# A change to a kernel

A Trainium2 kernel in Tile for eight cores. Each change is traced through the code before it is run; then its result is given, and at the end why.

## The inputs

From the reference program:

~~~python
D_MODEL = 4096
BATCH = 1
SEQ = 512
DEPTH = 1
N_MIXERS = 2
HEAD_DIM = 64
N_Q_HEADS = D_MODEL // HEAD_DIM
N_KV_HEADS = N_Q_HEADS // 8
GROUP = N_Q_HEADS // N_KV_HEADS
ATTN_INNER = N_Q_HEADS * HEAD_DIM
KV_DIM = N_KV_HEADS * HEAD_DIM
ATTN_IN_COLS = 2 * ATTN_INNER + 2 * KV_DIM
WINDOW = 128
BLOCK = 128
CONV_INNER = D_MODEL
CONV_WIDTH = 31
CONV_IN_COLS = 3 * CONV_INNER
N_ATTN_LAYERS = (DEPTH + N_MIXERS - 1) // N_MIXERS
N_CONV_LAYERS = DEPTH // N_MIXERS
EPS = 1e-5
kernel_name = "hybrid_swa_sink_conformer_conv"
_drawn_inputs = setup_float32
def setup_float32(seed: int = 0) -> dict:
    key = jax.random.key(0)
    ks = jax.random.split(key, 18)
    nrm = jax.random.normal
    NA, NC = N_ATTN_LAYERS, N_CONV_LAYERS
    return {
        "x": nrm(ks[0], (BATCH, SEQ, D_MODEL), jnp.float32),
        "norm_g": 1.0 + 0.01 * nrm(ks[1], (DEPTH, D_MODEL), jnp.float32),
        "attn_w_in": nrm(ks[2], (NA, D_MODEL, ATTN_IN_COLS), jnp.float32) * D_MODEL ** -0.5,
        "attn_b_in": 0.01 * nrm(ks[3], (NA, ATTN_IN_COLS), jnp.float32),
        "attn_sinks": 0.5 * nrm(ks[4], (NA, N_Q_HEADS), jnp.float32),
        "attn_w_out": nrm(ks[5], (NA, ATTN_INNER, D_MODEL), jnp.float32) * ATTN_INNER ** -0.5,
        "attn_b_out": 0.01 * nrm(ks[6], (NA, D_MODEL), jnp.float32),
        "conv_w_in": nrm(ks[7], (NC, D_MODEL, CONV_IN_COLS), jnp.float32) * D_MODEL ** -0.5,
        "conv_b_in": 0.01 * nrm(ks[8], (NC, CONV_IN_COLS), jnp.float32),
        "conv_dw_w": nrm(ks[9], (NC, CONV_WIDTH, CONV_INNER), jnp.float32) * CONV_WIDTH ** -0.5,
        "conv_dw_b": 0.01 * nrm(ks[10], (NC, CONV_INNER), jnp.float32),
        "conv_ln_g": 1.0 + 0.01 * nrm(ks[11], (NC, CONV_INNER), jnp.float32),
        "conv_ln_b": 0.01 * nrm(ks[12], (NC, CONV_INNER), jnp.float32),
        "conv_w_out": nrm(ks[13], (NC, CONV_INNER, D_MODEL), jnp.float32) * CONV_INNER ** -0.5,
        "conv_b_out": 0.01 * nrm(ks[14], (NC, D_MODEL), jnp.float32),
        "final_g": 1.0 + 0.01 * nrm(ks[15], (D_MODEL,), jnp.float32),
    }
def setup_float32(seed=0):
    import zlib
    import numpy as np
    out = dict(_drawn_inputs(seed))
    spreads = {}
    factors = {'norm_g': 8.0,
     'attn_b_in': 8.0,
     'attn_sinks': 64.0,
     'attn_b_out': 200.0,
     'final_g': 180.856}
    for name, (base, spread) in spreads.items():
        noise = np.random.default_rng([zlib.crc32(name.encode()), seed]).standard_normal(out[name].shape)
        drawn = base * np.exp(spread * noise) if base else spread * noise
        out[name] = __import__('jax').numpy.asarray(drawn.astype(out[name].dtype))
    for name, factor in factors.items():
        out[name] = (out[name] * factor).astype(out[name].dtype)
    return out
def setup_inputs():
    return {k: jnp.asarray(v).astype(jnp.bfloat16) for k, v in setup_float32(0).items()}
~~~

## The kernel

This version passes the check below.

~~~python
from concourse import bass, mybir
from concourse.replica_groups import PhysicalAddress, get_dma_mask_from_physical, logical_to_physical_core_id
BF = mybir.dt.bfloat16
F16 = mybir.dt.float16
F32 = mybir.dt.float32
ALU = mybir.AluOpType
ACTF = mybir.ActivationFunctionType
AX = mybir.AxisListType
PSUM = bass.MemoryType.PSUM
ALL8 = ("core_a", "core_b", "hbm")
GROUPS = [list(range(8))]
EPS = 1e-5
D = 4096
NEG = -1.0e30
XSCALE = 2.0 ** -6
def _root_route(arm):
    first = arm.logical - arm.logical % 8
    root = PhysicalAddress.from_phys(logical_to_physical_core_id(first))
    masks = [get_dma_mask_from_physical(logical_to_physical_core_id(first + r), root.phys) for r in range(8)]
    return root, masks
def input_shard_spec():
    return {
        "attn_sinks": (None, ALL8),
        "attn_w_out": (None, None, ALL8),
        "attn_b_out": (None, ALL8),
        "final_g": (ALL8,),
    }
def kernel(tc, ins, outs):
    nc = tc.nc
    x = ins["x"][0]
    w_in = ins["attn_w_in"][0]
    b_in = ins["attn_b_in"][0]
    w_out = ins["attn_w_out"][0]
    b_out = ins["attn_b_out"]
    sinks = ins["attn_sinks"]
    norm_g = ins["norm_g"]
    final_g = ins["final_g"]
    out = outs[0]
    pid_act = nc.scalar.partition_id()
    wv = w_in.rearrange("(k p) c -> p k c", p=128)
    wo = w_out.rearrange("(k p) c -> p k c", p=128)
    from contextlib import ExitStack
    with ExitStack() as es:
        const = es.enter_context(tc.sbuf_pool(name="const", bufs=1))
        big = es.enter_context(tc.sbuf_pool(name="big", bufs=1))
        wpool = es.enter_context(tc.sbuf_pool(name="wpool", bufs=16))
        sqp = es.enter_context(tc.sbuf_pool(name="sqp", bufs=1))
        xgp = es.enter_context(tc.sbuf_pool(name="xgp", bufs=1))
        kvp = es.enter_context(tc.sbuf_pool(name="kvp", bufs=1))
        small = es.enter_context(tc.sbuf_pool(name="small", bufs=4))
        work = es.enter_context(tc.sbuf_pool(name="work", bufs=2))
        accp = es.enter_context(tc.psum_pool(name="accp", bufs=5))
        sp = es.enter_context(tc.psum_pool(name="sp", bufs=2))
        ptp = es.enter_context(tc.psum_pool(name="ptp", bufs=1))
        es.enter_context(tc.manual_schedule(engines={mybir.EngineType.PE}))
        warm = const.tile([128, 512], BF, name="warm")
        nc.vector.memset(warm[:], 0.0)
        warm_ps = ptp.tile([128, 512], F32, name="pt_ps")
        for _ in range(8):
            nc.tensor.matmul(warm_ps[:], lhsT=warm[:, 0:128], rhs=warm[:], start=True, stop=True)
        xg = xgp.tile([128, 32, 512], F16, name="xg", offset=0)
        wkv = kvp.tile([128, 32, 128], BF, name="wkv", offset=0)
        def load_kv(k0, k1, eng, pid):
            eng.dma_start(wkv[:, k0:k1, 0:64], wv[:, k0:k1, bass.ds(pid * 64 + 4096, 64)])
            eng.dma_start(wkv[:, k0:k1, 64:128], wv[:, k0:k1, bass.ds(pid * 64 + 4608, 64)])
        def load_w(g, base, eng, pid, splits=((0, 4),)):
            t = wpool.tile([128, 4, 512], BF, name="w")
            for a, b in splits:
                eng.dma_start(t[:, a:b, :], wv[:, 4 * g + a:4 * g + b, bass.ds(pid * 512 + base, 512)])
            return t
        wQ = []
        load_kv(0, 4, nc.scalar, pid_act)
        wQ.append(load_w(0, 0, nc.scalar, pid_act, ((0, 1), (1, 4))))
        gT_b = const.tile([128, 1, 32], BF, name="gT_b")
        nc.sync.dma_start_transpose(gT_b[:], norm_g[0].rearrange("(k p) -> k p", p=128))
        gT = const.tile([128, 32], F32, name="gT")
        nc.vector.tensor_scalar(gT[:], gT_b[:, 0, :], XSCALE, None, ALU.mult)
        sq_acc = sqp.tile([128, 2, 512], F32, name="sq_acc", offset=0)
        kgroups = [(0, 1), (1, 2), (2, 4)] + [(4 * i, 4 * i + 4) for i in range(1, 8)]
        pid = None
        nsq = 0
        with tc.sbuf_pool(name="stage", bufs=3) as stage:
            for gi, (k0, k1) in enumerate(kgroups):
                n = k1 - k0
                xt = stage.tile([128, 4, 512], BF, name="xt")
                nc.sync.dma_start_transpose(xt[:, 0:n, :], x[:, 128 * k0:128 * k1])
                for k in range(k0, k1):
                    nc.vector.tensor_scalar(xg[:, k, :], xt[:, k - k0, :], gT[:, k:k + 1], None, ALU.mult)
                if k0 < 2:
                    nc.scalar.activation(sq_acc[:, k0:k1, :], xt[:, 0:n, :], ACTF.Square)
                else:
                    for a in range(0, n, 2):
                        sq = sqp.tile([128, 2, 512], F32, name=f"sq{nsq % 3}", offset=4096 * (1 + nsq % 3))
                        nsq += 1
                        nc.scalar.activation(sq[:], xt[:, a:a + 2, :], ACTF.Square)
                        nc.vector.tensor_tensor(sq_acc[:], sq_acc[:], sq[:], ALU.add)
                if k0 == 2:
                    pid = nc.sync.partition_id()
                    load_kv(4, 12, nc.sync, pid)
                elif k0 >= 4:
                    wQ.append(load_w(k0 // 4, 0, nc.sync, pid))
                    if k0 == 8:
                        load_kv(12, 32, nc.sync, pid)
        wZ = [load_w(g, 5120, nc.sync, pid) for g in range(8)]
        attn = es.enter_context(tc.sbuf_pool(name="attn", bufs=2))
        pid_g = nc.gpsimd.partition_id()
        bq_b = const.tile([128, 9], BF, name="bq_b")
        bias = const.tile([128, 9], F32, name="bias")
        bv = b_in.rearrange("(c p) -> p c", p=128)
        with nc.allow_non_contiguous_dma("per-partition biases"):
            nc.gpsimd.dma_start(bq_b[:, 0:4], bv[:, bass.ds(pid_g * 4, 4)])
            nc.gpsimd.dma_start(bq_b[:, 4:8], bv[:, bass.ds(pid_g * 4 + 40, 4)])
            bk = b_in.unsqueeze(1)
            nc.gpsimd.dma_start(bq_b[0:64, 8:9], bk[bass.ds(pid_g * 64 + 4096, 64), :])
            nc.gpsimd.dma_start(bq_b[64:128, 8:9], bk[bass.ds(pid_g * 64 + 4608, 64), :])
        sink_b = const.tile([128, 8], BF, name="sink_b")
        nc.gpsimd.dma_start(sink_b[:], sinks.broadcast_to([128, 8]))
        ident_f = const.tile([128, 128], F32, name="ident_f")
        nc.gpsimd.memset(ident_f[:], 0.0)
        nc.gpsimd.affine_select(out=ident_f[:], in_=ident_f[:], compare_op=ALU.not_equal, fill=1.0, base=0,
                                pattern=[[-1, 128]], channel_multiplier=1)
        ident_b = const.tile([128, 128], BF, name="ident_b")
        nc.gpsimd.tensor_copy(ident_b[:], ident_f[:])
        ones_b = const.tile([128, 128], BF, name="ones_b")
        nc.gpsimd.memset(ones_b[:], 1.0)
        eps_x = const.tile([128, 1], F32, name="eps_x")
        nc.gpsimd.memset(eps_x[:], EPS * XSCALE * XSCALE)
        eps_o = const.tile([128, 1], F32, name="eps_o")
        nc.gpsimd.memset(eps_o[:], EPS)
        mask = const.tile([128, 256], F32, name="mask")
        nc.gpsimd.memset(mask[:], 0.0)
        nc.gpsimd.affine_select(out=mask[:], in_=mask[:], compare_op=ALU.is_gt, fill=NEG, base=0,
                                pattern=[[1, 256]], channel_multiplier=-1)
        nc.gpsimd.affine_select(out=mask[:], in_=mask[:], compare_op=ALU.is_ge, fill=NEG, base=128,
                                pattern=[[-1, 256]], channel_multiplier=1)
        nc.gpsimd.tensor_copy(bias[:], bq_b[:])
        halfb = const.tile([128, 4], F32, name="halfb")
        nc.gpsimd.tensor_scalar(halfb[:], bias[:, 4:8], 0.5, None, ALU.mult)
        sink_f = const.tile([128, 8], F32, name="sink_f")
        nc.gpsimd.tensor_copy(sink_f[:], sink_b[:])
        kz = const.tile([128, 2, 512], F16, name="kz")
        nc.gpsimd.memset(kz[:], 0.0)
        vz = const.tile([128, 2, 4, 128], BF, name="vz")
        nc.gpsimd.memset(vz[:], 0.0)
        accA = [accp.tile([128, 512], F32, name="acc") for _ in range(5)]
        def mm_a(c, k):
            w = wkv[:, k, :] if c == 0 else wQ[k // 4][:, k % 4, 128 * (c - 1):128 * c]
            nc.tensor.matmul(accA[c][:], lhsT=w, rhs=xg[:, k, :], start=(k == 0), stop=(k == 31))
        KSEQ = 28
        for k in range(KSEQ):
            for c in range(5):
                mm_a(c, k)
        for k in range(KSEQ, 32):
            mm_a(0, k)
        sq1 = work.tile([128, 512], F32, name="t")
        nc.vector.tensor_tensor(sq1[:], sq_acc[:, 0, :], sq_acc[:, 1, :], ALU.add)
        sqh = work.tile([128, 512], BF, name="th")
        nc.vector.tensor_copy(sqh[:], sq1[:])
        sql = work.tile([128, 512], BF, name="th")
        nc.vector.tensor_tensor(sql[:], sq1[:], sqh[:], ALU.subtract)
        ssum_ps = ptp.tile([128, 512], F32, name="pt_ps")
        nc.tensor.matmul(ssum_ps[:], lhsT=ones_b[:], rhs=sqh[:], start=True, stop=False)
        nc.tensor.matmul(ssum_ps[:], lhsT=ones_b[:], rhs=sql[:], start=False, stop=True)
        std = work.tile([128, 512], F32, name="zb")
        nc.scalar.activation(std[:], ssum_ps[:], ACTF.Sqrt, bias=eps_x[:], scale=XSCALE * XSCALE / D)
        rstd_bc = const.tile([128, 512], F32, name="rstd_bc")
        nc.vector.reciprocal(rstd_bc[:], std[:])
        for c in range(1, 5):
            for k in range(KSEQ, 32):
                mm_a(c, k)
        qT = const.tile([128, 4, 512], F16, name="qT")
        kvT = const.tile([128, 512], BF, name="kvT")
        gate = const.tile([128, 4, 512], BF, name="gate")
        def scaled(ps):
            t = work.tile([128, 512], F32, name="t")
            nc.vector.tensor_tensor(t[:], ps[:], rstd_bc[:], ALU.mult)
            return t
        def evac_k():
            t = scaled(accA[0])
            nc.vector.tensor_scalar(kz[0:64, 0, :], t[0:64, :], bias[0:64, 8:9], None, ALU.add)
            nc.scalar.activation(kvT[:], t[:], ACTF.Identity, bias=bias[:, 8:9])
            nc.vector.tensor_copy(kz[64:128, 1, :], kz[0:64, 0, :])
        def evac_v():
            v_ps = ptp.tile([128, 4, 128], BF, name="pt_ps")
            for j in range(4):
                nc.tensor.transpose(v_ps[:, j, :], kvT[:, 128 * j:128 * j + 128], ident_b[:])
            nc.vector.tensor_copy(vz[:, 0, :, 0:64], v_ps[:, :, 64:128])
            nc.scalar.copy(vz[:, 1, :, 64:128], v_ps[:, :, 64:128])
        def evac_q(c):
            t = scaled(accA[1 + c])
            nc.scalar.activation(qT[:, c, :], t[:], ACTF.Identity, bias=bias[:, c:c + 1])
        z_ps, o_ps, att = {}, {}, {}
        def z_mm(c, k):
            if k == 0:
                z_ps[c] = accp.tile([128, 512], F32, name="acc")
            nc.tensor.matmul(z_ps[c][:], lhsT=wZ[k // 4][:, k % 4, 128 * c:128 * c + 128], rhs=xg[:, k, :],
                             start=(k == 0), stop=(k == 31))
        def z_gate(c):
            t = scaled(z_ps[c])
            th = work.tile([128, 512], BF, name="th")
            nc.scalar.activation(th[:], t[:], ACTF.Tanh, bias=halfb[:, c:c + 1], scale=0.5)
            zb = work.tile([128, 512], F32, name="zb")
            nc.gpsimd.tensor_scalar(zb[:], t[:], bias[:, 4 + c:5 + c], 0.5, ALU.add, ALU.mult)
            nc.vector.scalar_tensor_tensor(gate[:, c, :], th[:], 1.0, zb[:], ALU.add, ALU.mult)
        def scores(c, i):
            if i == 0:
                m = small.tile([128, 4, 2], F32, name="m")
                s_sb = attn.tile([128, 4, 2, 256], F32, name="s_sb")
                att[c] = m, s_sb
            m, s_sb = att[c]
            w = 128 if i == 0 else 256
            s_ps = sp.tile([128, 2, 256], F32, name="s_ps")
            nc.tensor.matmul(s_ps[:, :, 0:w], lhsT=qT[:, c, 128 * i:128 * i + 128],
                             rhs=kz[:, :, 128 * (i + 1) - w:128 * (i + 1)], start=True, stop=True)
            for h in range(2):
                nc.vector.tensor_tensor_reduce(
                    out=s_sb[:, i, h, 0:w], in0=s_ps[:, h, 0:w], in1=mask[:, 256 - w:256], scale=0.125,
                    scalar=sink_f[:, 2 * c + h:2 * c + h + 1], op0=ALU.add, op1=ALU.max, accum_out=m[:, i, h:h + 1])
        def softmax(c):
            m, s_sb = att[c]
            nm = small.tile([128, 4, 2], F32, name="nm")
            nc.vector.tensor_scalar(nm[:], m[:], -1.0, None, ALU.mult)
            es_ = small.tile([128, 4, 2], F32, name="es")
            nc.vector.tensor_tensor(es_[:], nm[:], sink_f[:, 2 * c:2 * c + 2].unsqueeze(1).broadcast_to([128, 4, 2]), ALU.add)
            nc.scalar.activation(es_[:], es_[:], ACTF.Exp)
            den = small.tile([128, 4, 2], F32, name="den")
            p = attn.tile([128, 4, 2, 256], BF, name="p")
            for h in range(2):
                for i in range(4):
                    w = 128 if i == 0 else 256
                    nc.scalar.activation(p[:, i, h, 0:w], s_sb[:, i, h, 0:w], ACTF.Exp, bias=nm[:, i, h:h + 1],
                                         accum_out=den[:, i, h:h + 1])
            rd = small.tile([128, 4, 2], F32, name="rd")
            for h in range(2):
                nc.vector.tensor_tensor(rd[:, :, h], den[:, :, h], es_[:, :, h], ALU.add)
                nc.vector.reciprocal(rd[:, :, h], rd[:, :, h])
                for i in range(4):
                    w = 128 if i == 0 else 256
                    nc.vector.tensor_scalar(p[:, i, h, 0:w], p[:, i, h, 0:w], rd[:, i, h:h + 1], None, ALU.mult)
            att[c] = p, []
        def transposed(c, h):
            p, pts = att[c]
            pt_ps = ptp.tile([128, 7, 128], BF, name="pt_ps")
            n = 0
            for i in range(4):
                for b in range(1 if i == 0 else 2):
                    nc.tensor.transpose(pt_ps[:, n, :], p[:, i, h, 128 * b:128 * b + 128], ident_b[:])
                    n += 1
            pt = attn.tile([128, 7, 128], BF, name=f"pt{h}")
            nc.scalar.copy(pt[:], pt_ps[:])
            pts.append(pt)
        def weighted(c):
            p, pts = att[c]
            o_ps[c] = accp.tile([128, 512], F32, name="acc")
            for i in range(4):
                parts = [(h, kb, 0 if i == 0 else 2 * i - 1 + (kb - i + 1)) for h in range(2)
                         for kb in range(max(i - 1, 0), i + 1)]
                for j, (h, kb, n) in enumerate(parts):
                    nc.tensor.matmul(o_ps[c][:, 128 * i:128 * i + 128], lhsT=vz[:, h, kb, :], rhs=pts[h][:, n, :],
                                     start=(j == 0), stop=(j == len(parts) - 1))
        every = [big.tile([128, 8, 1024], BF, name="every0"), sqp.tile([128, 8, 1024], BF, name="every1", offset=0)]
        mine = [big.tile([128, 1024], BF, name=f"mine{i}") for i in range(2)]
        def gated(c):
            nc.vector.tensor_tensor(mine[c // 2][:, 512 * (c % 2):512 * (c % 2) + 512], o_ps[c][:], gate[:, c, :], ALU.mult)
        def exchange(i):
            with tc.collective(replica_groups=GROUPS, shared_outs=[every[i][:]], sems=1) as cc:
                (recv,) = cc.sems
                inc = cc.remote_dma_broadcast_einops(every[i][:], mine[i][:], remote_sem=recv, repeat="R p f -> S p R f")
                cc.wait_inc(recv, inc, acquire=[every[i][:]])
        plan = {}
        def at(pos, fn, *args):
            plan.setdefault(pos, []).append((fn, args))
        evac_k()
        evac_q(0)
        at(4, evac_v)
        for c in range(4):
            base = 6 + 26 * c
            if c < 3:
                at(base, evac_q, c + 1)
            for i in range(4):
                at(base + 3 * i, scores, c, i)
            at(base + 9, softmax, c)
            at(base + 30, transposed, c, 0)
            at(base + 36, transposed, c, 1)
            at(base + 44, weighted, c)
            at(32 * c + 32, z_gate, c)
            at(base + 44, gated, c)
        at(6 + 26 + 44, exchange, 0)
        for n in range(129):
            for fn, args in plan.pop(n, ()):
                fn(*args)
            if n < 128:
                z_mm(n // 32, n % 32)
        assert not plan
        exchange(1)
        wO = []
        for r in range(8):
            t = wpool.tile([128, 4, 512], BF, name="w")
            nc.sync.dma_start(t[:], wo[:, 4 * r:4 * r + 4, :])
            wO.append(t)
        resid_b = const.tile([128, 4, 512], BF, name="resid_b")
        nc.sync.dma_start(resid_b[:], x.rearrange("(t p) c -> p t c", p=128)[:, :, bass.ds(pid * 512, 512)])
        bo_b = const.tile([128, 512], BF, name="bo_b")
        nc.sync.dma_start(bo_b[:], b_out.broadcast_to([128, 512]))
        fg_b = const.tile([128, 512], BF, name="fg_b")
        nc.sync.dma_start(fg_b[:], final_g[:].unsqueeze(0).broadcast_to([128, 512]))
        resid = kvp.tile([128, 4, 512], F32, name="resid", offset=0)
        for t in range(4):
            nc.gpsimd.tensor_tensor(resid[:, t, :], resid_b[:, t, :], bo_b[:], ALU.add)
        accO = [accp.tile([128, 512], F32, name="acc") for _ in range(4)]
        for t in range(4):
            for r in range(8):
                for j in range(2):
                    nc.tensor.matmul(accO[t][:], lhsT=every[0][:, r, 512 * j + 128 * t:512 * j + 128 * t + 128],
                                     rhs=wO[r][:, j, :], start=(r == 0 and j == 0), stop=False)
        got = [xgp.tile([128, 8, 257], F32, name=f"got{t}", offset=t * 8224) for t in range(4)]
        for t in range(4):
            nc.gpsimd.memset(got[t][:], 0.0)
        es.enter_context(tc.manual_schedule(engines={mybir.EngineType.DVE, mybir.EngineType.Activation}))
        cc = es.enter_context(tc.collective(replica_groups=GROUPS, shared_outs=[g[:] for g in got], sems=4))
        def produce(t):
            for r in range(8):
                for j in range(2):
                    nc.tensor.matmul(accO[t][:], lhsT=every[1][:, r, 512 * j + 128 * t:512 * j + 128 * t + 128],
                                     rhs=wO[r][:, 2 + j, :], start=False, stop=(r == 7 and j == 1))
            res = work.tile([128, 512], F32, name="t")
            nc.vector.tensor_tensor(res[:], accO[t][:], resid[:, t, :], ALU.add)
            send = work.tile([128, 512], F32, name="zb")[:, 0:257]
            sqo = work.tile([128, 512], BF, name="th")
            nc.scalar.activation(sqo[:], res[:], ACTF.Square, accum_out=send[:, 256:257])
            nc.vector.tensor_tensor(send[:, 0:256].bitcast(BF), res[:], fg_b[:], ALU.mult)
            for arm in tc.SwitchCoreId([mybir.EngineType.Pool], n=128):
                root, masks = _root_route(arm)
                rank = arm.logical % 8
                cc.remote_dma(got[t][:, rank, :], send, remote_sem=cc.sems[t], pid=root.pnc, routing_id=root.rid,
                              dma_engine_mask=masks[rank])
                if rank == 0:
                    cc.wait_inc(cc.sems[t], sum(m.bit_count() for m in masks), acquire=[got[t][:]])
        def normalise(t):
            ss = small.tile([128, 1], F32, name="ss")
            nc.vector.tensor_reduce(ss[:], got[t][:, :, 256:257].rearrange("p r o -> p (r o)"), AX.X, ALU.add)
            sd = small.tile([128, 1], F32, name="sd")
            nc.scalar.activation(sd[:], ss[:], ACTF.Sqrt, bias=eps_o[:], scale=1.0 / D)
            rs = small.tile([128, 1], F32, name="rs")
            nc.vector.reciprocal(rs[:], sd[:])
            gb = got[t][:].bitcast(BF)
            nc.vector.tensor_scalar(gb[:, 0:6, 0:512], gb[:, 0:6, 0:512], rs[:], None, ALU.mult)
            nc.scalar.activation(gb[:, 6:8, 0:512], gb[:, 6:8, 0:512], ACTF.Copy, scale=rs[:])
            nc.sync.dma_start(out[0, 128 * t:128 * t + 128, :].rearrange("p (r c) -> p r c", r=8), gb[:, :, 0:512])
        for t in range(4):
            produce(t)
            if t > 0:
                normalise(t - 1)
        normalise(3)
~~~

## The check

Each version is built for the chip and then run in the instruction-level simulator with its race detector on. The run must end, and the outputs must be finite and agree with the reference within bounds. A version can fail by a data race, a semaphore race, a deadlock, NaN or inf, wrong values, a read of memory that it has not written, or a refusal by the build. The simulator fills memory that was never written with NaN and refuses most reads of bytes that still belong to an earlier tile. Tile gives a tile its slot at its first write; tiles of one tag take their slots in the order in which the code first writes them, while other ready work may be reordered; a deadlock over slots is found when the kernel is built.

## Change 1, to the kernel above

~~~diff
--- before.py
+++ after.py
@@ -63,27 +63,30 @@
         def load_kv(k0, k1, eng, pid):
             eng.dma_start(wkv[:, k0:k1, 0:64], wv[:, k0:k1, bass.ds(pid * 64 + 4096, 64)])
             eng.dma_start(wkv[:, k0:k1, 64:128], wv[:, k0:k1, bass.ds(pid * 64 + 4608, 64)])
-        def load_w(g, base, eng, pid, splits=((0, 4),)):
-            t = wpool.tile([128, 4, 512], BF, name="w")
-            for a, b in splits:
-                eng.dma_start(t[:, a:b, :], wv[:, 4 * g + a:4 * g + b, bass.ds(pid * 512 + base, 512)])
-            return t
-        wQ = []
+        wQ = [None] * 8
+        def new_w():
+            return wpool.tile([128, 4, 512], BF, name="w")
+        def load_w(t, g, base, eng, pid, a=0, b=4):
+            eng.dma_start(t[:, a:b, :], wv[:, 4 * g + a:4 * g + b, bass.ds(pid * 512 + base, 512)])
+        wQ[0], wQ[1] = new_w(), new_w()
+        load_w(wQ[0], 0, 0, nc.scalar, pid_act, 0, 1)
         load_kv(0, 4, nc.scalar, pid_act)
-        wQ.append(load_w(0, 0, nc.scalar, pid_act, ((0, 1), (1, 4))))
+        load_w(wQ[0], 0, 0, nc.scalar, pid_act, 1, 4)
+        load_kv(4, 12, nc.scalar, pid_act)
+        load_w(wQ[1], 1, 0, nc.scalar, pid_act)
         gT_b = const.tile([128, 1, 32], BF, name="gT_b")
-        nc.sync.dma_start_transpose(gT_b[:], norm_g[0].rearrange("(k p) -> k p", p=128))
         gT = const.tile([128, 32], F32, name="gT")
-        nc.vector.tensor_scalar(gT[:], gT_b[:, 0, :], XSCALE, None, ALU.mult)
         sq_acc = sqp.tile([128, 2, 512], F32, name="sq_acc", offset=0)
-        kgroups = [(0, 1), (1, 2), (2, 4)] + [(4 * i, 4 * i + 4) for i in range(1, 8)]
         pid = None
         nsq = 0
-        with tc.sbuf_pool(name="stage", bufs=3) as stage:
-            for gi, (k0, k1) in enumerate(kgroups):
+        with tc.sbuf_pool(name="stage", bufs=4) as stage:
+            for k0, k1 in [(0, 1), (1, 2), (2, 4)] + [(4 * i, 4 * i + 4) for i in range(1, 8)]:
                 n = k1 - k0
                 xt = stage.tile([128, 4, 512], BF, name="xt")
                 nc.sync.dma_start_transpose(xt[:, 0:n, :], x[:, 128 * k0:128 * k1])
+                if k0 == 0:
+                    nc.sync.dma_start_transpose(gT_b[:], norm_g[0].rearrange("(k p) -> k p", p=128))
+                    nc.vector.tensor_scalar(gT[:], gT_b[:, 0, :], XSCALE, None, ALU.mult)
                 for k in range(k0, k1):
                     nc.vector.tensor_scalar(xg[:, k, :], xt[:, k - k0, :], gT[:, k:k + 1], None, ALU.mult)
                 if k0 < 2:
@@ -94,14 +97,24 @@
                         nsq += 1
                         nc.scalar.activation(sq[:], xt[:, a:a + 2, :], ACTF.Square)
                         nc.vector.tensor_tensor(sq_acc[:], sq_acc[:], sq[:], ALU.add)
-                if k0 == 2:
+                if k0 == 4:
                     pid = nc.sync.partition_id()
-                    load_kv(4, 12, nc.sync, pid)
-                elif k0 >= 4:
-                    wQ.append(load_w(k0 // 4, 0, nc.sync, pid))
-                    if k0 == 8:
-                        load_kv(12, 32, nc.sync, pid)
-        wZ = [load_w(g, 5120, nc.sync, pid) for g in range(8)]
+                if k0 == 12:
+                    load_kv(12, 20, nc.sync, pid)
+                if k0 == 24:
+                    load_kv(20, 32, nc.sync, pid)
+                if k0 >= 8:
+                    g = k0 // 4 if k0 < 24 else 0
+                    if g:
+                        wQ[g] = new_w()
+                        load_w(wQ[g], g, 0, nc.sync, pid)
+        for g in (6, 7):
+            wQ[g] = new_w()
+            load_w(wQ[g], g, 0, nc.sync, pid)
+        wZ = []
+        for g in range(8):
+            wZ.append(new_w())
+            load_w(wZ[g], g, 5120, nc.sync, pid)
         attn = es.enter_context(tc.sbuf_pool(name="attn", bufs=2))
         pid_g = nc.gpsimd.partition_id()
         bq_b = const.tile([128, 9], BF, name="bq_b")
@@ -121,6 +134,7 @@
                                 pattern=[[-1, 128]], channel_multiplier=1)
         ident_b = const.tile([128, 128], BF, name="ident_b")
         nc.gpsimd.tensor_copy(ident_b[:], ident_f[:])
+        tiny = const.tile([128, 1], F32, name="tiny")
         ones_b = const.tile([128, 128], BF, name="ones_b")
         nc.gpsimd.memset(ones_b[:], 1.0)
         eps_x = const.tile([128, 1], F32, name="eps_x")
@@ -146,12 +160,11 @@
         def mm_a(c, k):
             w = wkv[:, k, :] if c == 0 else wQ[k // 4][:, k % 4, 128 * (c - 1):128 * c]
             nc.tensor.matmul(accA[c][:], lhsT=w, rhs=xg[:, k, :], start=(k == 0), stop=(k == 31))
-        KSEQ = 28
-        for k in range(KSEQ):
+        KSUM, KSEQ = 26, 28
+        for k in range(KSUM):
             for c in range(5):
                 mm_a(c, k)
-        for k in range(KSEQ, 32):
-            mm_a(0, k)
+        nc.scalar.activation(tiny[:], eps_x[:], ACTF.Sqrt)
         sq1 = work.tile([128, 512], F32, name="t")
         nc.vector.tensor_tensor(sq1[:], sq_acc[:, 0, :], sq_acc[:, 1, :], ALU.add)
         sqh = work.tile([128, 512], BF, name="th")
@@ -165,7 +178,10 @@
         nc.scalar.activation(std[:], ssum_ps[:], ACTF.Sqrt, bias=eps_x[:], scale=XSCALE * XSCALE / D)
         rstd_bc = const.tile([128, 512], F32, name="rstd_bc")
         nc.vector.reciprocal(rstd_bc[:], std[:])
-        for c in range(1, 5):
+        for k in range(KSUM, KSEQ):
+            for c in range(5):
+                mm_a(c, k)
+        for c in range(5):
             for k in range(KSEQ, 32):
                 mm_a(c, k)
         qT = const.tile([128, 4, 512], F16, name="qT")
@@ -274,18 +290,18 @@
         evac_q(0)
         at(4, evac_v)
         for c in range(4):
-            base = 6 + 26 * c
+            base = 2 + 26 * c
             if c < 3:
                 at(base, evac_q, c + 1)
             for i in range(4):
                 at(base + 3 * i, scores, c, i)
             at(base + 9, softmax, c)
-            at(base + 30, transposed, c, 0)
-            at(base + 36, transposed, c, 1)
-            at(base + 44, weighted, c)
+            at(base + 32, transposed, c, 0)
+            at(base + 38, transposed, c, 1)
+            at(base + 46, weighted, c)
             at(32 * c + 32, z_gate, c)
-            at(base + 44, gated, c)
-        at(6 + 26 + 44, exchange, 0)
+            at(base + 46, gated, c)
+        at(2 + 26 + 46, exchange, 0)
         for n in range(129):
             for fn, args in plan.pop(n, ()):
                 fn(*args)
@@ -315,9 +331,11 @@
                                      rhs=wO[r][:, j, :], start=(r == 0 and j == 0), stop=False)
         got = [xgp.tile([128, 8, 257], F32, name=f"got{t}", offset=t * 8224) for t in range(4)]
         for t in range(4):
-            nc.gpsimd.memset(got[t][:], 0.0)
+            nc.gpsimd.memset(got[t][:, 1:8, :], 0.0)
         es.enter_context(tc.manual_schedule(engines={mybir.EngineType.DVE, mybir.EngineType.Activation}))
+        nc.scalar.activation(tiny[:], eps_o[:], ACTF.Sqrt)
         cc = es.enter_context(tc.collective(replica_groups=GROUPS, shared_outs=[g[:] for g in got], sems=4))
+        cc.wait_entry_barrier(synchronizes=[])
         def produce(t):
             for r in range(8):
                 for j in range(2):
@@ -325,17 +343,18 @@
                                      rhs=wO[r][:, 2 + j, :], start=False, stop=(r == 7 and j == 1))
             res = work.tile([128, 512], F32, name="t")
             nc.vector.tensor_tensor(res[:], accO[t][:], resid[:, t, :], ALU.add)
-            send = work.tile([128, 512], F32, name="zb")[:, 0:257]
+            send = got[t][:, 0, :]
             sqo = work.tile([128, 512], BF, name="th")
             nc.scalar.activation(sqo[:], res[:], ACTF.Square, accum_out=send[:, 256:257])
             nc.vector.tensor_tensor(send[:, 0:256].bitcast(BF), res[:], fg_b[:], ALU.mult)
             for arm in tc.SwitchCoreId([mybir.EngineType.Pool], n=128):
                 root, masks = _root_route(arm)
                 rank = arm.logical % 8
-                cc.remote_dma(got[t][:, rank, :], send, remote_sem=cc.sems[t], pid=root.pnc, routing_id=root.rid,
-                              dma_engine_mask=masks[rank])
                 if rank == 0:
-                    cc.wait_inc(cc.sems[t], sum(m.bit_count() for m in masks), acquire=[got[t][:]])
+                    cc.wait_inc(cc.sems[t], sum(m.bit_count() for m in masks[1:]), acquire=[got[t][:, 1:8, :]])
+                else:
+                    cc.remote_dma(got[t][:, rank, :], send, remote_sem=cc.sems[t], pid=root.pnc,
+                                  routing_id=root.rid, dma_engine_mask=masks[rank])
         def normalise(t):
             ss = small.tile([128, 1], F32, name="ss")
             nc.vector.tensor_reduce(ss[:], got[t][:, :, 256:257].rearrange("p r o -> p (r o)"), AX.X, ALU.add)
@@ -344,9 +363,14 @@
             rs = small.tile([128, 1], F32, name="rs")
             nc.vector.reciprocal(rs[:], sd[:])
             gb = got[t][:].bitcast(BF)
-            nc.vector.tensor_scalar(gb[:, 0:6, 0:512], gb[:, 0:6, 0:512], rs[:], None, ALU.mult)
+            rows = out[0, 128 * t:128 * t + 128, :].rearrange("p (r c) -> p r c", r=8)
+            for a, b in ((0, 3), (3, 6)):
+                nc.vector.tensor_scalar(gb[:, a:b, 0:512], gb[:, a:b, 0:512], rs[:], None, ALU.mult)
             nc.scalar.activation(gb[:, 6:8, 0:512], gb[:, 6:8, 0:512], ACTF.Copy, scale=rs[:])
-            nc.sync.dma_start(out[0, 128 * t:128 * t + 128, :].rearrange("p (r c) -> p r c", r=8), gb[:, :, 0:512])
+            for arm in tc.SwitchCoreId([mybir.EngineType.SP], n=128):
+                if arm.logical % 8 == 0:
+                    for a, b in ((0, 3), (3, 8)):
+                        nc.sync.dma_start(rows[:, a:b, :], gb[:, a:b, 0:512])
         for t in range(4):
             produce(t)
             if t > 0:
~~~

### Trace

1. Hunks in order.
 - Loader hunk: `wQ` becomes a list of eight. `new_w` takes tiles of tag `w`. Groups 0 and 1 and wkv 0..12 go on the ACT queue. The `stage` pool goes from 3 to 4 bufs, and the norm_g transpose moves after the first x transpose.
 - Second loader hunk: wkv 12..20 at `k0 == 12` and 20..32 at `k0 == 24`. wQ 2..5 load in the loop, 6 and 7 after it, then `wZ`.
 - `tiny`, a [128, 1] const tile, is added.
 - `KSUM = 26`: the sum-of-squares matmuls (tag `pt_ps`) move before k = 26, and a `Sqrt` on `tiny` is added.
 - Plan hunk: `base` goes from 6 + 26c to 2 + 26c. The offsets 30/36/44 become 32/38/46, and exchange 0 moves to 74.
 - Memset hunk: `got[t][:, 1:8, :]` only, a second `tiny` activation, and `cc.wait_entry_barrier(synchronizes=[])`.
 - produce: `send` is `got[t][:, 0, :]`. Rank 0 waits on seven masks and the others send.
 - normalise: the scaling and the store are split, and the store runs on rank 0 only.

2. Are all weight pieces loaded once, under the right name? Group 0 is loaded as 0..1 and 1..4, and group 1 as 0..4. In the loop, `k0` = 8, 12, 16, 20 gives g = 2, 3, 4, 5, while `k0` = 24 and 28 give g = 0 and load nothing. The tail loads 6 and 7. The wkv ranges 0..4, 4..12, 12..20 and 20..32 tile 0..32. `pid` is set at `k0 == 4`, before its first use at 8. Tag `w` takes 8 + 8 = 16 tiles against `bufs=16`, and `wO` reuses them in order. Nothing is missing.

3. Does `gT` exist when first read? At `k0 == 0` the transpose into `gT_b` and the multiply into `gT` stand before `for k in range(k0, k1)`, which reads `gT[:, 0:1]`. The write comes first in program order. Both transposes are issued from SP, so they form one transpose stream in the sense of the Trainium skill's page "DMA: Bandwidth & Descriptors".

4. Does the space still hold, in bytes per partition?
 - const: 25024 before, 25056 with `tiny` padded to 32.
 - big: 16384 + 4096 = 20480. wpool: 65536. sqp: 16384.
 - xgp: 4 × 8224 = 32896. kvp: 8192. small: 8 tags × 4 × 32 = 1024.
 - work: 2 × 5120 = 10240. attn: 2 × (8192 + 4096 + 1792 + 1792) = 31744.
 
 The sum is 211552 against about 212,800. The larger stage, 4 × 4096 = 16384, is closed before attn opens with 31744, so it does not raise the peak. It fits with about 1,200 to spare.

5. Can the earlier sum-of-squares matmul stall or corrupt anything? `ssum_ps` is in the one `pt_ps` bank and the five `accA` tiles lie in other banks, so `start=True` there clears no bits of `accA`. PE waits at k = 26 for `sqh` and `sql`, which need `sq_acc` after all x groups. Those need only loads, DVE and ACT. The later `for k in range(KSUM, KSEQ)` covers 26 and 27 for five columns, and the last loop covers 28..31 for five columns, so each `accA[c]` gets k = 0..31 once with `stop` at 31. The PE order has no cycle. The `tiny` activation reads `eps_x`, which a memset wrote earlier in the code.

6. Plan positions by hand, with base = 2, 28, 54, 80.
 - scores(c, 0) is at base and evac_q(c) at the previous base (evac_q(0) is called before the loop), so qT is written before it is read.
 - transposed at 34/40, 60/66, 86/92, 112/118; softmax at 11, 37, 63, 89. Each softmax precedes its transposes.
 - weighted at 48, 74, 100, 126.
 - z_gate at 32c + 32: 32, 64, 96, 128.
 - gated at base + 46: 48, 74, 100, 126.
 
 All keys are at most 128, so `assert not plan` holds. `exchange` 0 is appended at 74 after gated(1), so `mine[0]` is complete there.

7. Does every gated(c) follow z_gate(c)? c = 0: 48 after 32. c = 1: 74 after 64. c = 2: 100 after 96. c = 3: 126 comes before 128. In the old plan base was 84 and 84 + 44 = 128, the same key as z_gate(3), and `at(32 * c + 32, z_gate, c)` was appended first, so the order was right. Now the loop at n = 126 runs weighted(3) and gated(3), then `z_mm(3, 30)`. At n = 127 comes `z_mm(3, 31)`, and only at n = 128 does z_gate(3) run.

8. What does gated(3) read? Its line is `nc.vector.tensor_tensor(mine[c // 2][:, ...], o_ps[c][:], gate[:, c, :], ALU.mult)` with `gate[:, 3, :]`. The only writer of that slice is `nc.vector.scalar_tensor_tensor(gate[:, c, :], ...)` in z_gate(3). Could dependency tracking put that write first? Dependencies follow the order of the code: the read is traced first, so the later write becomes a write-after-read that must wait. The order is therefore enforced the wrong way round on every schedule.

9. What lies in those bytes? `gate` is one const tile with bufs=1 that got its slot at z_gate(0), and slices 0..2 are written. Slice 3 (1024 bytes per partition) has no writer before this read. const is opened first and never closed, so no other printed tile has owned those bytes. The simulator's fill there is NaN, and no other tile has written those bytes, so no stale-tile refusal applies. The product of `o_ps[3]` and NaN makes `mine[1][:, 512:1024]` NaN on every core. `exchange(1)` spreads it into `every[1]`, `accO` takes it through `wO[r][:, 3, :]`, and all four output row tiles follow.

10. Do the accumulator slots still work with the new order? First writes of `acc` are z0 (0), z1 (32), o0 (48), z2 (64), o1 (74), z3 (96), o2 (100), o3 (126). evac_k and evac_q at 0, 0, 2, 28, 54 free the five `accA` slots before each is wanted, z0 is read at 32 and z1 at 64, and o0 is read at 48. There is no deadlock before the fault.

11. The tail, briefly. On every core `send` row 0 is written by ACT (column 256) and DVE (0..256) before it is sent or reduced. Rows 1..8 are zeroed by the memset, so non-root cores reduce finite zeros there. The root waits on the sum over `masks[1:]`, matching seven senders. The store pieces 0..3 and 3..8 cover eight rows on rank 0. How `wait_entry_barrier(synchronizes=[])` orders a peer's write against the root's memset is not in the printed lines, so that stays open.

12. Weighing. The fault certain on every schedule is the read of `gate[:, 3, :]` at position 126, before its writer at 128. It comes earlier in the kernel than the open barrier question. Its effect is NaN from the fill, met in the DVE product or in what follows. A report as an unwritten read (G) is the near alternative, but a NaN report is more likely. The forecast is failure with NaN.

Verdict before the run: it produces NaN or inf (chance of passing: 3 in 100).

### Result

The version read memory that it had not written, or went out of bounds.

~~~text
concourse.bass_interp.WorkerFailure: Worker process crashed during simulation: 5 (exit code 1), 6 (exit code 1)
Worker 5 raised RuntimeError: Attempt to read data for sbuf tensor gate_520 (id: 74) accessed memory that's uninitialized
(The other workers' errors are in this exception's `raised`, and on stderr.)
~~~

## Trying a fix

Steps 7 to 9 found it: `gate_520` (id 74), read uninitialized by worker 5, is `gate`, whose slice 3 `gated` reads at 126 and `z_gate` writes at 128. `gated` must never precede `z_gate`; z_mm(3, 31) at 127 forbids an earlier gate, so `gated` moves.

~~~diff
--- before.py
+++ after.py
@@ -301,5 +301,5 @@
             at(base + 46, weighted, c)
             at(32 * c + 32, z_gate, c)
-            at(base + 46, gated, c)
+            at(max(base + 46, 32 * c + 32), gated, c)
         at(2 + 26 + 46, exchange, 0)
         for n in range(129):
~~~

`gated` now stands at 48, 74, 100 and 128. At 128 `z_gate` is appended first, so slice 3 is written before its read, and exchange(0) at 74 still follows gated(1). No space changes, and o3 only keeps its accumulator slot two positions longer. The main risk is in the tail, which the first fault hid: the entry barrier with `synchronizes=[]`, the send from row 0 of `got`, and a store on rank 0 only. Chance of passing: 82 in 100.

The patched version passed the check.

The run confirms that `gated(3)` after `z_gate(3)` removes the refused read; it was not run on a chip. The patch cures the fault: only c = 3 moves, from 126 to 128, and the product needs its gate in any case. The tail hunks passed along with the rest; no run tested them alone.

## Why change 1 failed

The rule comes from the check: memory must be written before it is read, and Tile takes dependencies in code order, so a plan entry that reads a slice has to be traced after its writer. Before the change a tie in the plan, resolved by append order, protected this read. By the code a chip would be harmed too: the second half of `mine[1]` would hold `o_ps[3]` times whatever lay in those bytes instead of `o_ps[3]` times the gate.

The trace in hindsight. The trace reached the real cause, but its forecast of NaN was not what was reported. Steps 7 and 8 decided it, and they hold.

Step 9 is false in "The product of `o_ps[3]` and NaN makes `mine[1][:, 512:1024]` NaN on every core": the read itself was refused on worker 5, so the product was not formed there, and the spread to the outputs that the step derives from it falls too. Step 12 is false in "Its effect is NaN from the fill" and wrong in "a NaN report is more likely": it weighed the unwritten read as the near alternative, and that was the report.

The space sum of step 4 recounts to 211552 of about 212,800. Step 11 left the entry barrier open; the patched version keeps that call and passes the simulator, which settles nothing for a chip.

To carry over. When a change shifts the base of a hand-written plan while another entry keeps its own formula, recompute every position for the last trip too and check that each reader still follows the writer of the slice it reads, ties included.
